# A change to a kernel

A Trainium2 kernel in raw Bass. Each change is traced through the code before it is run; then its result is given, and at the end why.

## The inputs

From the reference program:

~~~python
D_MODEL = 1024
BATCH = 1
SEQ = 512
DEPTH = 1
D_MIX = D_MODEL
RMS_EPS = 1e-6
MLSTM_HEADS = 4
MLSTM_DQK = 128
MLSTM_DV = 128
MLSTM_CHUNK = 64
MLA_HEADS = 4
MLA_Q_RANK = 256
MLA_KV_RANK = 128
MLA_NOPE = 128
MLA_ROPE = 64
MLA_DV = 128
MLA_DQK = MLA_NOPE + MLA_ROPE
ATTN_Q_BLOCK = 128
ROPE_THETA = 10000.0
PEER_HEADS = 8
PEER_N_KEYS = 128
PEER_N_EXPERTS = PEER_N_KEYS * PEER_N_KEYS
PEER_D_KEY = 256
PEER_TOPK = 16
PEER_TOKEN_BLOCK = 128
IN_SPLITS = (
    MLSTM_HEADS * MLSTM_DQK,
    MLSTM_HEADS * MLSTM_DQK,
    MLSTM_HEADS * MLSTM_DV,
    MLSTM_HEADS * MLSTM_DV,
    MLSTM_HEADS,
    MLSTM_HEADS,
    MLA_Q_RANK,
    MLA_KV_RANK,
    MLA_ROPE,
)
D_IN = sum(IN_SPLITS)
kernel_name = 'hybrid_mlstm_mla_peer_layer'
_drawn_inputs = setup_inputs
def setup_inputs(seed: int = 0) -> dict:
    key = jax.random.key(seed)
    ks = jax.random.split(key, 24)
    f32 = jnp.float32
    def normal(k, shape, scale):
        return jax.random.normal(k, shape, f32) * scale
    def gain(k, shape):
        return 1.0 + 0.02 * jax.random.normal(k, shape, f32)
    x = jax.random.normal(ks[0], (BATCH, SEQ, D_MODEL), f32)
    offsets = jax.random.randint(ks[1], (BATCH, 1), 0, 1024, dtype=jnp.int32)
    positions = (offsets + jnp.arange(SEQ, dtype=jnp.int32)[None, :]).astype(jnp.int32)
    return {
        'x': x,
        'positions': positions,
        'attn_norm_g': gain(ks[2], (DEPTH, D_MODEL)),
        'w_in': normal(ks[3], (DEPTH, D_MODEL, D_IN), D_MODEL ** -0.5),
        'b_igate': normal(ks[4], (DEPTH, MLSTM_HEADS), 0.1),
        'b_fgate': jnp.linspace(3.0, 6.0, MLSTM_HEADS, dtype=f32)[None, :] + normal(ks[5], (DEPTH, MLSTM_HEADS), 0.1),
        'mlstm_norm_g': gain(ks[6], (DEPTH, MLSTM_HEADS * MLSTM_DV)),
        'cq_norm_g': gain(ks[7], (DEPTH, MLA_Q_RANK)),
        'w_uq': normal(ks[8], (DEPTH, MLA_Q_RANK, MLA_HEADS * MLA_DQK), MLA_Q_RANK ** -0.5),
        'ckv_norm_g': gain(ks[9], (DEPTH, MLA_KV_RANK)),
        'w_ukv': normal(ks[10], (DEPTH, MLA_KV_RANK, MLA_HEADS * (MLA_NOPE + MLA_DV)), MLA_KV_RANK ** -0.5),
        'q_norm_g': gain(ks[11], (DEPTH, MLA_DQK)),
        'k_norm_g': gain(ks[12], (DEPTH, MLA_DQK)),
        'w_out': normal(ks[13], (DEPTH, D_MIX, D_MODEL), D_MIX ** -0.5),
        'ffn_norm_g': gain(ks[14], (DEPTH, D_MODEL)),
        'peer_w_q': normal(ks[15], (DEPTH, D_MODEL, PEER_HEADS * PEER_D_KEY), D_MODEL ** -0.5),
        'peer_keys_1': normal(ks[16], (DEPTH, PEER_N_KEYS, PEER_D_KEY // 2), (PEER_D_KEY // 2) ** -0.5),
        'peer_keys_2': normal(ks[17], (DEPTH, PEER_N_KEYS, PEER_D_KEY // 2), (PEER_D_KEY // 2) ** -0.5),
        'peer_u': normal(ks[18], (DEPTH, PEER_N_EXPERTS, D_MODEL), D_MODEL ** -0.5),
        'peer_v': normal(ks[19], (DEPTH, PEER_N_EXPERTS, D_MODEL), PEER_HEADS ** -0.5),
    }
def setup_inputs(seed=0):
    import zlib
    import numpy as np
    out = dict(_drawn_inputs(seed))
    spreads = {}
    factors = {'b_igate': 64.0,
     'mlstm_norm_g': 26.317,
     'cq_norm_g': 6.922,
     'ckv_norm_g': 5.536,
     'q_norm_g': 6.882,
     'k_norm_g': 6.886,
     'ffn_norm_g': 8.0}
    for name, (base, spread) in spreads.items():
        noise = np.random.default_rng([zlib.crc32(name.encode()), seed]).standard_normal(out[name].shape)
        drawn = base * np.exp(spread * noise) if base else spread * noise
        out[name] = jnp.asarray(drawn.astype(out[name].dtype))
    for name, factor in factors.items():
        out[name] = (out[name] * factor).astype(out[name].dtype)
    return out
~~~

## The kernel

This version passes the check below. Parts that the changes do not touch are left out, as marked.

~~~python
import itertools
from contextlib import ExitStack
import concourse.bass as bass
import numpy as np
from concourse import mybir
F32 = mybir.dt.float32
F32R = mybir.dt.float32r
I32 = mybir.dt.int32
U32 = mybir.dt.uint32
ALU = mybir.AluOpType
ACT = mybir.ActivationFunctionType
AX_X = mybir.AxisListType.X
P = 128
D = 1024
S = 512
TB = S // P
KD = D // P
# ... lines 18 to 33 left out
NK = 128
# ... lines 35 to 37 left out
TWO_PI = 2.0 * np.pi
# ... lines 39 to 56 left out
E_BLOCKS = NK
GROUP = 4
PAIR = 2 * GROUP
V_RING = 8
GROUPS = E_BLOCKS // GROUP
KEPT = 3
SAVED = E_BLOCKS - KEPT * GROUP
ND = S - P
NE = 32
NA = ND - NE
# ... lines 67 to 69 left out
CHUNKS = NA // CHUNK
BATCH = 4
BATCHES = NA // BATCH
PRE_BODY, PRE_TRIPS = 4, 18
MAIN_BODY, MAIN_TRIPS = 8, 6
# ... lines 75 to 78 left out
PER_BATCH = MAIN_BODY * PER_BLOCK // MAIN_BATCHES
BATCHES_IN = [(2 * j, 2 * j + 1) for j in range(MAIN_BODY)]
PRE = PRE_BODY * PRE_TRIPS
POST = PRE + MAIN_BODY * MAIN_TRIPS
POOL_FIRST, SHARE_FROM = 16, 20
# ... lines 84 to 86 left out
assert E_BLOCKS - POST == 2 * RING and PRE_BODY == RING and MAIN_BODY % RING == 0
assert MAIN_BATCHES * MAIN_TRIPS >= BATCHES > MAIN_BATCHES * (MAIN_TRIPS - 1) and MAIN_BATCHES * BATCH == 2 * CHUNK
EXP_TRIP, TRI_TRIP = PRE_TRIPS - 3, PRE_TRIPS - 2
NORM_AT, TAB_AT = 62, 68
SHARED = list(range(SHARE_FROM, POST, 2))
DOTS = [""] * POST + ["aa"] * 4 + [""] * 4
for _n in range(POST):
    if _n + 2 in SHARED:
        DOTS[_n] = "aa"
for _n in [*range(PRE - 25, PRE, 2), *range(PRE + 1, PRE + 32, 2), PRE + 4, PRE + 14, PRE + 24]:
    DOTS[_n] += "b"
for _n in [*range(PRE - 14, PRE, 4), *range(PRE + 32, POST)]:
# ... lines 99 to 101 left out
for _n in range(POST + 4, E_BLOCKS):
# ... lines 103 to 107 left out
ORDER = [(kind, ALL_DOTS[:x].count(kind)) for x, kind in enumerate(ALL_DOTS)]
def dots_before(n):
    return len("".join(DOTS[:n]))
DOTS_PRE = dots_before(PRE)
GELU_TRIP = 4
ADDS_LEFT = GATHERS - dots_before(E_BLOCKS)
ADD_GROUPS = GROUPS - 2
def adds_of(g):
    return g * ADDS_LEFT // ADD_GROUPS - (g - 1) * ADDS_LEFT // ADD_GROUPS if g <= ADD_GROUPS else 0
assert "b" not in "".join(DOTS[PRE + GELU_TRIP * MAIN_BODY:])
# ... lines 118 to 163 left out
INDEX = {name: n for n, (name, _) in enumerate(JOBS)}
ENGINE_OF = dict(JOBS)
NTH = {name: sum(e == eng for _, e in JOBS[: n + 1]) for n, (name, eng) in enumerate(JOBS)}
# ... lines 167 to 171 left out
def build(nc, a):
    ctx = ExitStack()
    with ctx:
        base = 16512
        def at(name, kb, shape, dt=F32):
            return nc.alloc_sbuf_tensor_at(name, shape, dt, offset=base + int(kb * 1024))
        def sem(name):
            return ctx.enter_context(nc.semaphore(name))
# ... lines 180 to 210 left out
        g_i, g_f, g_tmp, g_F, g_u, g_M = [
            at(n, 186.5 + 2 * i, [H, S]) for i, n in enumerate(("g_i", "g_f", "g_tmp", "g_F", "g_u", "g_M"))]
# ... lines 213 to 247 left out
        wq_raw = [at(f"wq_raw{i}", kb, [P, KD, UNIT]) for i, kb in enumerate((42, 117.5, 106))]
        wq_hi = [at(f"wq_hi{i}", kb, [P, KD, UNIT], F32R) for i, kb in enumerate((126, 66))]
        wq_lo = [at(f"wq_lo{i}", kb, [P, KD, UNIT], F32R) for i, kb in enumerate((194, 74))]
        qryT = at("qryT", 186, [P, 3, S])
        keysT = at("keysT", 206.25, [P, 2, NK])
        best_v = at("best_v", 86, [P, 2, TB, PH, TOPK])
        best_i = at("best_i", 90, [P, 2, TB, PH, TOPK], U32)
        best_tmp = at("best_tmp", 94, [P, 2, NK])
        u_raw = at("u_raw", 118, [P, 4, KD, P])
        u_hi = at("u_hi", 134, [P, 4, KD, P], F32R)
        u_lo = at("u_lo", 54, [P, 4, KD, P], F32R)
        act_out = at("act_out", 104, [P, RING, NA])
        stage = [at(f"stage{i}", kb, [P, NK, CHUNK]) for i, kb in enumerate((38, 150))]
        oh2 = at("oh2", 70, [P, OH_RING, BATCH, NK])
        gate_rows = at("gate_rows", 78, [P, OH_RING, BATCH, NK])
# ... lines 263 to 281 left out
        g1 = at("g1", 103.125, [P, NE])
        fold = at("fold", 203.125, [P, NE])
        acc_b = at("acc_b", 182, [P, D])
        idx0 = at("idx0", 20, [P, SLOTS], I32)
        z0 = at("z0", 20.5, [P, SLOTS])
        g0 = at("g0", 21, [P, SLOTS])
        w0 = at("w0", 21.5, [P, SLOTS])
        ROW_KB = {kb: at(f"rows_{kb}", kb, [P, D]) for kb in (110, 114, 195, 199, 38, 42, 46, 50, 162, 118, 122, 126, 130, 34, 177)}
        WIDE, MAIN, POST_KB, LATE = (110, 114, 195, 199, 38, 42, 46, 50), (110, 114, 195, 199), (162, 110, 114), (118, 122, 126, 130, 34, 177)
        U_WIDE = DOTS_PRE // len(WIDE) * len(WIDE)
        POST_TURNS = 3
        U_LATE = U_DOTS + POST_TURNS * len(POST_KB)
        U_SLOT = [WIDE[s % len(WIDE)] if s < U_WIDE else MAIN[s % len(MAIN)] if s < U_DOTS
                  else POST_KB[(s - U_DOTS) % len(POST_KB)] if s < U_LATE
                  else (LATE + POST_KB)[(s - U_LATE) % (len(POST_KB) + len(LATE))] for s in range(len(ORDER))]
        U_ROWS = len(WIDE)
# ... lines 298 to 304 stand in the diff
        act_in = [at(f"act_in{q}", kb, [P, GROUP, NA]) for q, kb in enumerate((86, 91.5))]
        gates = at("gates", 104, [P, CHUNKS, GROUP, CHUNK])
        gate_pairs = [at(f"gate_pairs{m}", kb, [P, CHUNKS, PAIR, CHUNK]) for m, kb in enumerate((150, 22))]
        w32 = at("w32", 197, [P, GROUP, NA])
        w_hi = [at(f"w_hi{q}", kb, [P, GROUP, NA], F32R) for q, kb in enumerate((186, 166))]
# ... lines 310 to 316 stand in the diff
        x_in = [sem(f"x_in{t}") for t in range(TB)]
        c_in = sem("c_in")
        wi_in = [sem(f"wi_in{i}") for i in range(3)]
        chi_ready = sem("chi_ready")
        clo_ready = sem("clo_ready")
        wihi_ready = sem("wihi_ready")
        wihi_half = sem("wihi_half")
        wilo_ready = sem("wilo_ready")
        hhi_ready = sem("hhi_ready")
        keys_in = sem("keys_in")
        pos_in = sem("pos_in")
        wsmall_in = sem("wsmall_in")
        wout_in = sem("wout_in")
        wohi_ready = sem("wohi_ready")
        wolo_ready = sem("wolo_ready")
        mixhi_ready = sem("mixhi_ready")
# ... lines 333 to 362 left out
        den_ready = sem("den_ready")
        h_scaled = sem("h_scaled")
        h_sq_ready = sem("h_sq_ready")
        h_root = sem("h_root")
        h_normed = sem("h_normed")
        qk_ready = sem("qk_ready")
        pad_ready = sem("pad_ready")
        rowmax_ready = sem("rowmax_ready")
        mixed_ready = sem("mixed_ready")
        x2_ready = sem("x2_ready")
        x2_sq = sem("x2_sq")
        h2_ready = sem("h2_ready")
        h2hi_ready = sem("h2hi_ready")
        h2lo_ready = sem("h2lo_ready")
        gate_pre = sem("gate_pre")
# ... lines 378 to 384 stand in the diff
        z_done = sem("z_done")
        act_ready = sem("act_ready")
        act_saved = [sem(f"act_saved{i}") for i in range(RING)]
        oh_ready = sem("oh_ready")
        oh_square = sem("oh_square")
        oh_scalar = sem("oh_scalar")
        tab_ready = sem("tab_ready")
# ... lines 392 to 398 stand in the diff
        vhi_ready = sem("vhi_ready")
        vlo_ready = sem("vlo_ready")
        w_ready = sem("w_ready")
        whi_ready = sem("whi_ready")
        wlo_ready = sem("wlo_ready")
        y_done = sem("y_done")
        v_done = sem("v_done")
        y_added = sem("y_added")
        idx_ready = sem("idx_ready")
        ug_in = {kb: sem(f"rows_in_{kb}") for kb in ROW_KB}
        g1_in = sem("g1_in")
        yT_ready = sem("yT_ready")
        yT_turned = sem("yT_turned")
        dot_done = sem("dot_done")
        h2_placed = sem("h2_placed")
# ... lines 414 to 431 left out
        def lo_slot(n):
            return n % 4 if n < POST else n % 2
        def wait_ulo(eng, i, base, body):
            if isinstance(i, int):
                n = i * body + base
                if n < POOL_FIRST:
                    eng.wait_ge(ulo_pool, n + 1)
                elif n < SHARE_FROM:
                    eng.wait_ge(ulo_dve, n + 1 - POOL_FIRST)
                elif n in SHARED:
                    eng.wait_ge(ulo_pool, POOL_FIRST + SHARED.index(n) + 1)
                else:
                    eng.wait_ge(ulo_dve, n + 1 - POOL_FIRST - sum(m < n for m in SHARED))
            elif base % 2 == 0:
                eng.wait_ge(ulo_pool, i * (body // 2) + (POOL_FIRST + (base - SHARE_FROM) // 2 + 1))
            else:
                eng.wait_ge(ulo_dve, i * (body // 2) + (SHARE_FROM - POOL_FIRST + (base - SHARE_FROM - 1) // 2 + 1))
# ... lines 449 to 453 left out
        def _(sp):
# ... lines 455 to 475 left out
            for r in range(3, UNITS):
                load_unit(r)
            arrived(sp, ("S", H - 1, TB - 1))
            sp.dma_start(w_out[:], a["w_out"].rearrange("(k p) n -> p k n", p=P)).then_inc(wout_in, 16)
            arrived(sp, ("pv", *attention_units()[-1]))
            sp.dma_start(ffn_gain[:], a["ffn_gain"]).then_inc(gain_in, 16)
            wq_v = a["w_q"].rearrange("(k p) n -> p k n", p=P)
            for h in range(PH):
                if h == 1:
                    sp.wait_ge(mixed_ready, 1)
                if h == 2:
                    arrived(sp, ("out", TB - 1, 1))
                if h >= 3:
                    sp.wait_ge(wqlo_ready, h - 2)
                sp.dma_start(wq_raw[h % 3][:], wq_v[:, :, h * UNIT:(h + 1) * UNIT]).then_inc(wq_in[h % 3], 16)
# ... lines 491 to 515 stand in the diff
                    sp.wait_ge(h2_placed, 1)
# ... lines 517 to 523 stand in the diff
                sp.dma_start(gate_d[:, :, bass.ds(i * 2 + chunk, 1)].rearrange("g p o n t -> p g (o n t)"),
                             stage[chunk][:].rearrange("p (g n) t -> p g (n t)", n=PAIR)).then_inc(gate_saved[chunk], 16)
            def main(i, last=False):
# ... lines 527 to 535 stand in the diff
                        save_gates(i - 1, 1)
            sp.wait_ge(tri_ready, 2 * (TB - 1) + 1)
# ... lines 538 to 551 stand in the diff
                             gate_d[bass.ds(pair, 1)].rearrange("o p c n t -> (o p) (c n t)")
                             ).then_inc(pairs_in[m], 16)
            def half_pair(pair, half):
# ... lines 555 to 581 stand in the diff
                    if not isinstance(p, int) or p + 2 >= KEPT:
                        load_act(p + (2 - KEPT), r % 2)
                if r % 2 == 0:
                    if not isinstance(p, int) or p + 4 < GROUPS:
                        load_pair(pair, (r // 2 + 1) % 2)
                    elif p + 3 < GROUPS:
# ... lines 588 to 600 stand in the diff
                for r in range(4):
                    second(i * 4 + r, r, i * 2 + r // 2)
            for p in range(GROUPS - 4, GROUPS):
                second(p, p % 4, p // 2)
            sp.wait_ge(dot_done, GATHERS)
            sp.dma_start(a["out"][0:P, :], x_res[:, 0, :]).then_inc(out_saved, 16)
            for o in range(6):
                half, t = o // 3, 1 + o % 3
                ds = slice(half * 512, (half + 1) * 512)
                sp.wait_ge(y_added, o + 1)
                sp.dma_start(a["out"][t * P:(t + 1) * P, ds], x_res[:, t, ds]).then_inc(out_saved, 16)
            sp.wait_ge(out_saved, 16 * 7)
        @block.gpsimd
        def _(pool):
            def split_unit(r):
                pool.wait_ge(wihi_ready, r + 1)
                if r == 0:
                    pool.wait_ge(wihi_half, 1)
                nc.gpsimd.tensor_tensor(wi_lo[:, r % 2, :, :], wi_raw[:, r % 3, :, :],
                                        wi_hi[:, r % 2, :, :].bitcast(F32), ALU.subtract).then_inc(wilo_ready, 1)
# ... lines 621 to 648 left out
            def split_out(k):
                pool.wait_ge(wohi_ready, k + 1)
                nc.gpsimd.tensor_tensor(wo_lo[:, k, :], w_out[:, k, :], wo_hi[k].bitcast(F32),
                                        ALU.subtract).then_inc(wolo_ready, 1)
# ... lines 653 to 661 left out
            for h in range(PH):
                pool.wait_ge(wqhi_ready, h + 1)
                nc.gpsimd.tensor_tensor(wq_lo[h % 2][:], wq_raw[h % 3][:], wq_hi[h % 2][:].bitcast(F32),
                                        ALU.subtract).then_inc(wqlo_ready, 1)
            def split_u(n):
# ... lines 667 to 669 left out
                nc.gpsimd.tensor_tensor(u_lo[:, n % 4, :, :], u_raw[:, n % 4, :, :],
                                        u_hi[:, n % 4, :, :].bitcast(F32), ALU.subtract).then_inc(ulo_pool, 1)
            v_flat = a["v"].rearrange("n p d -> (n p) d")
            def gather_u(s):
# ... lines 674 to 684 left out
                if s == U_LATE:
                    pool.wait_ge(z_done, E_BLOCKS)
                at_x = idx0[:, x:x + 1] if kind in "av" else idx1[:, x:x + 1]
                nc.gpsimd.indirect_dma_start(
                    ROW_KB[U_SLOT[s]][:], None, a["u"] if kind in "ab" else v_flat,
                    bass.IndirectOffsetOnAxis(ap=at_x, axis=0)).then_inc(ug_in[U_SLOT[s]], 16)
# ... lines 691 to 705 left out
        def _(act):
# ... lines 707 to 711 left out
            def copy(out, src):
                return nc.scalar.activation(out, src, ACT.Copy)
# ... lines 714 to 723 left out
            for k in range(KD):
                act.wait_ge(xT_in[k], 16)
                nc.scalar.activation(hT_hi[:, k, :], xT[:, k, :], ACT.Copy,
# ... lines 727 to 737 left out
            for t in range(TB):
                emptied(act, ("c", t))
                for x, (c0, c1) in enumerate(((N_Q, N_KV), (N_KV, N_KR), (N_KR, NW))):
# ... lines 741 to 769 left out
            def take_v(i, t):
                j = ("mv", i, t)
                arrived(act, j)
                free(nc.scalar.activation(v_aug[:, t, 2 * i:2 * i + 2, 0:DH],
                                          bank(j)[:, 0:UNIT].rearrange("p (h d) -> p h d", h=2), ACT.Copy,
# ... lines 775 to 814 left out
            for n in range(len(units) + LAG_T):
# ... lines 816 to 820 left out
                if n >= LAG_T:
# ... lines 822 to 827 left out
                    free(nc.scalar.activation(pT[:, (n - LAG_T) % 3, 0:w], bank(j)[:, 0:w], ACT.Copy), j)
# ... lines 829 to 838 left out
            for k in range(KD):
                j = ("mT", k)
                arrived(act, j)
                if k < H:
                    nc.scalar.activation(mix_hi[:, k, :], bank(j), ACT.Copy,
                                         scale=vecs[:, V_ML + k:V_ML + k + 1]).then_inc(mixhi_ready, 1)
                else:
                    nc.scalar.activation(mix_hi[:, k, :], bank(j), ACT.Copy).then_inc(mixhi_ready, 1)
            def take_h2(t):
                for i in range(2):
                    j = ("h2T", t, i)
                    arrived(act, j)
                    nc.scalar.activation(h2_hi[:, 4 * i:4 * i + 4, t * P:(t + 1) * P],
                                         bank(j).rearrange("p (k t) -> p k t", k=4), ACT.Copy
# ... lines 853 to 856 left out
                    arrived(act, ("qry", h - 2, 1))
                copy(wq_hi[h % 2][:], wq_raw[h % 3][:]).then_inc(wqhi_ready, 1)
            for t in range(TB):
                if t:
                    take_h2(t - 1)
                act.wait_ge(x2_ready, 2 * t + 2)
                if t == 3:
                    act.wait_ge(h2x_saved, 16)
                nc.scalar.activation(h2_nat[:, H2_SLOT[t], :], x_res[:, t, :], ACT.Square,
                                     accum_out=stat[:, 10, t:t + 1]).then_inc(x2_sq, 1)
                act.wait_ge(x2_sq, t + 1)
                root(stat[:, 11, t:t + 1])
                if t == 1:
                    act.wait_ge(mixed_ready, 1)
                    round_q(0)
            take_h2(TB - 1)
# ... lines 873 to 879 stand in the diff
                    act.wait_ge(z_done, n - 3)
                nc.scalar.activation(u_hi[:, j % 4, :, :], u_raw[:, j % 4, :, :], ACT.Copy).then_inc(uhi_ready, 1)
            for h in range(PH):
                for s in range(2):
                    j = ("qry", h, s)
                    n = 2 * h + s
                    arrived(act, j)
                    if n >= 4:
                        arrived(act, ("s12", (n - 3) // 2, 1))
                    free(copy(qryT[:, n % 3, :], bank(j)), j)
                if h + 2 < PH:
                    round_q(h + 2)
                if h == PH - 2:
                    round_u(0, 0, True)
            for n in range(1, LEAD):
# ... lines 895 to 897 left out
            nc.scalar.activation(h2_first, h2_nat[:, 0, :], ACT.Copy).then_inc(h2_placed, 1)
            def gelu(n, j, first=False):
                act.wait_ge(z_done, n + 1)
                if isinstance(n, int) and n >= SAVED:
                    nc.scalar.activation(act_kept[:, n - SAVED, :], ps[:, j % Z_BANKS, 0:NA], ACT.Gelu
# ... lines 903 to 906 left out
                nc.scalar.activation(act_out[:, j % RING, :], ps[:, j % Z_BANKS, 0:NA], ACT.Gelu).then_inc(act_ready, 1)
            def trip(i, exp_after=None):
                for j in range(PRE_BODY):
                    n = i * PRE_BODY + j
                    round_u(n + LEAD, j + LEAD, isinstance(n, int) and n + LEAD < RING)
                    gelu(n, j, isinstance(i, int) and i == 0)
# ... lines 913 to 916 left out
            with act.Fori(1, EXP_TRIP) as i:
                trip(i)
            trip(EXP_TRIP, exp_after=1)
            with act.Fori(EXP_TRIP + 1, PRE_TRIPS) as i:
                trip(i)
            round_u(PRE + LEAD, LEAD)
            act.wait_ge(dot_done, U_WIDE)
            def take_gates(i, b, first):
# ... lines 925 to 927 left out
                nc.scalar.activation(staged_at(b), gate_bank(b).rearrange("p w n -> p n w"), ACT.Copy).then_inc(gate_staged, 1)
            def token(i, b, w):
                return i * (MAIN_BATCHES * BATCH) + (b * BATCH + w + NE)
            def one_hot(i, b):
                slot, m = b % OH_RING, i * (MAIN_BATCHES // 2) + (b // 2)
                for w in range(BATCH):
                    at_t = tab[:, 2, bass.ds(token(i, b, w), 1)]
# ... lines 935 to 941 left out
            def main(i, first=False, last=False):
                for j in range(MAIN_BODY):
                    n = i * MAIN_BODY + (PRE + j)
                    if not last or i * MAIN_BATCHES + 2 * j < BATCHES:
                        take_gates(i, 2 * j, first)
                    if not last or i * MAIN_BATCHES + 2 * j + 3 < BATCHES:
                        one_hot(i, 2 * j + 3)
                    round_u(n + LEAD + 1, j + LEAD + 1)
                    gelu(n, j)
                    if not last or i * MAIN_BATCHES + 2 * j + 1 < BATCHES:
                        take_gates(i, 2 * j + 1, first)
                    if isinstance(i, int) and i == GELU_TRIP and j == 2:
                        act.wait_ge(dot_done, dots_before(PRE + GELU_TRIP * MAIN_BODY))
                        nc.scalar.activation(z1[:], z1[:], ACT.Gelu).then_inc(z1_ready, 1)
            main(0, True)
            with act.Fori(1, GELU_TRIP) as i:
                main(i)
# ... lines 959 to 966 stand in the diff
                    act.wait_ge(v_done, (g - 1) * GROUP)
                nc.scalar.activation(w_hi[q][:], w32[:], ACT.Copy).then_inc(whi_ready, 1)
            def round_group(g, q, turn, first=False):
                round_v(q * GROUP, turn)
                round_w(g, q, first)
                for j in range(1, GROUP):
                    round_v(q * GROUP + j, turn)
            for j in range(2 * RING):
                n = POST + j
                if n + LEAD + 1 < E_BLOCKS:
                    round_u(n + LEAD + 1, j + LEAD + 1)
                gelu(n, j)
                if j in (2, 3):
                    for b in range(2 * j - 4, 2 * j - 2):
                        round_v(b, 0)
# ... lines 982 to 986 left out
            act.wait_ge(z_done, E_BLOCKS)
            round_group(1, 1, 0, True)
            with act.Fori(1, GROUPS // 2) as i:
# ... lines 990 to 995 left out
        def _(dve):
# ... lines 997 to 1022 left out
            for k in range(KD):
                dve.wait_ge(hhi_ready, k + 1)
                nc.vector.scalar_tensor_tensor(
                    out=hT_lo[:, k, :], in0=xT[:, k, :], scalar=vecs[:, V_ATT + k:V_ATT + k + 1],
                    in1=hT_hi[:, k, :].bitcast(F32), op0=ALU.mult, op1=ALU.subtract).then_inc(hlo_ready, 1)
# ... lines 1028 to 1030 left out
            nc.vector.tensor_tensor(c_lo[:], c_raw[:], c_hi[:].bitcast(F32), ALU.subtract).then_inc(clo_ready, 1)
# ... lines 1032 to 1057 left out
            step(nc.vector.scalar_tensor_tensor(out=g_f[:], in0=g_f[:], scalar=0.0, in1=g_tmp[:],
                                                op0=ALU.min, op1=ALU.subtract))
# ... lines 1060 to 1065 left out
            step(nc.vector.tensor_tensor(g_u[:], g_i[:], g_F[:], ALU.subtract))
# ... lines 1067 to 1080 left out
            step(nc.vector.tensor_scalar(ang[:, 1, :, :], ang[:, 1, :, :], MAGIC, None, ALU.subtract))
            settle()
            c1 = 6.28125
            c2 = float(np.float32(np.round((TWO_PI - c1) * 2**20) / 2**20))
# ... lines 1085 to 1089 left out
            pi = float(np.float32(3.1415925))
# ... lines 1091 to 1134 left out
            for x, x_nat in enumerate((q_nat, k_nat)):
# ... lines 1136 to 1143 left out
                nc.vector.tensor_tensor(r1, r1, rtmp[:, 0, :, :, :], ALU.subtract).then_inc(qk_ready, 1)
# ... lines 1145 to 1164 left out
                dve.sem_inc(freed["D"], 1)
# ... lines 1166 to 1221 left out
            for k in range(KD):
# ... lines 1223 to 1225 left out
                if k < H:
                    free(nc.vector.scalar_tensor_tensor(
                        out=mix_lo[:, k, :], in0=bank(j), scalar=vecs[:, V_ML + k:V_ML + k + 1], in1=hi,
                        op0=ALU.mult, op1=ALU.subtract), j)
                else:
                    free(nc.vector.tensor_tensor(mix_lo[:, k, :], bank(j), hi, ALU.subtract), j)
            def take_h2(t):
                for i in range(2):
# ... lines 1234 to 1236 left out
                    nc.vector.tensor_tensor(h2_lo[part], bank(j).rearrange("p (k t) -> p k t", k=4),
                                            h2_hi[part].bitcast(F32), ALU.subtract).then_inc(h2lo_ready, 1)
                    dve.wait_ge(h2lo_ready, 2 * t + i + 1)
                    dve.sem_inc(freed["D"], 1)
# ... lines 1241 to 1250 left out
                    dve.sem_inc(freed["D"], 1)
# ... lines 1252 to 1260 left out
            for h in range(PH):
                for i in range(2):
                    j = ("s12", h, i)
                    arrived(dve, j)
                    for tt in range(2):
                        t = 2 * i + tt
                        sc = [bank(j)[:, (2 * tt + s) * NK:(2 * tt + s + 1) * NK] for s in range(2)]
# ... lines 1268 to 1282 left out
                    dve.sem_inc(freed["D"], 1)
            def choose(t):
                step(nc.vector.tensor_scalar(pay_f[:, 0, :, :], best_i[:, 0, t, :, :], float(NK), None, ALU.mult))
# ... lines 1286 to 1318 left out
                nc.vector.tensor_tensor(sc_v[:, t, :, :], sc_v[:, t, :, :], bc(tops[:], 2, TOPK), ALU.subtract
                                        ).then_inc(gate_pre, 1)
                for hh in range(2):
                    hs = slice(hh * PH // 2, (hh + 1) * PH // 2)
                    step(nc.vector.tensor_tensor(picked[:], bc(pay[:, hs, :], 2, TOPK), bc(sc_f[:, hs, :], 3, CAND),
                                                 ALU.subtract))
# ... lines 1325 to 1341 left out
                step(nc.vector.tensor_scalar(e_i[:, 2, :, :], e_i[:, 0, :, :], NK - 1, None, ALU.bitwise_and))
# ... lines 1343 to 1349 left out
            def split_u(n):
                dve.wait_ge(uhi_ready, n + 1)
                if n >= POST + 2:
                    dve.wait_ge(z_done, n - 1)
                nc.vector.tensor_tensor(u_lo[:, lo_slot(n), :, :], u_raw[:, n % 4, :, :],
                                        u_hi[:, n % 4, :, :].bitcast(F32), ALU.subtract).then_inc(ulo_dve, 1)
# ... lines 1356 to 1407 left out
            for n in range(POOL_FIRST - 2, PRE):
# ... lines 1409 to 1422 left out
            def one_hots(n):
# ... lines 1424 to 1427 left out
                if n % 2 == 0:
                    nc.vector.tensor_tensor(oh2[:, slot, :, :], bc(iota, 1, BATCH),
                                            bc(tab[:, 2, t0:t0 + BATCH], 2, NK), ALU.is_equal).then_inc(oh_ready, 1)
                for t in range(t0, t0 + BATCH):
                    w = t - t0
                    nc.vector.tensor_scalar(gate_rows[:, slot, w, :], iota, tab[:, 1, t:t + 1], tab[:, 0, t:t + 1],
                                            ALU.is_equal, ALU.mult).then_inc(oh_ready, 1)
            one_hots(0)
            one_hots(1)
            for i in range(MAIN_TRIPS):
                for j in range(MAIN_BODY):
                    splits_and_dots(PRE + i * MAIN_BODY + j)
                    for n in range(2):
                        if i * MAIN_BATCHES + 2 * j + 2 + n < BATCHES:
                            one_hots(i * MAIN_BATCHES + 2 * j + 2 + n)
# ... lines 1443 to 1449 stand in the diff
                    dve.wait_ge(wlo_ready, g)
                    m, half = divmod(g - 1, 2)
                    dve.wait_ge(pairs_in[m % 2], m // 2 * 16 + 16)
                    gate = gate_pairs[m % 2][:, :, half * GROUP:(half + 1) * GROUP, :]
                else:
                    dve.wait_ge(gates_in, 16)
                    gate = gates[:]
                if g < KEPT:
                    n0 = SAVED + g * GROUP
                    acts = act_kept[:, g * GROUP:(g + 1) * GROUP, :]
                    dve.wait_ge(act_ready, n0 + GROUP)
                else:
                    acts = act_in[g % 2][:]
                    dve.wait_ge(actg_in[g % 2], ((g - KEPT) // 2) * 16 + 16)
                nc.vector.tensor_tensor(
# ... lines 1465 to 1467 left out
            def split_w(g):
                dve.wait_ge(whi_ready, g + 1)
                nc.vector.tensor_tensor(w_lo[g % 2][:], w32[:], w_hi[g % 2][:].bitcast(F32),
                                        ALU.subtract).then_inc(wlo_ready, 1)
# ... lines 1472 to 1474 left out
            post_dots(POST)
            split_u(POST + 2)
            post_dots(POST + 1)
            split_u(POST + 3)
            post_dots(POST + 2)
            split_v(0)
            split_v(1)
            split_u(POST + 4)
            post_dots(POST + 3)
# ... lines 1484 to 1486 left out
            split_u(POST + 5)
            weights(0)
            post_dots(POST + 4)
            split_u(POST + 6)
            split_w(0)
            post_dots(POST + 5)
            split_u(POST + 7)
            weights(1)
            post_dots(POST + 6)
            post_dots(POST + 7)
            for g in range(1, GROUPS):
# ... lines 1498 to 1501 left out
                split_v(g * GROUP)
# ... lines 1503 to 1505 left out
                split_v(g * GROUP + 1)
                add(2)
                split_v(g * GROUP + 2)
                if g + 1 < GROUPS:
                    weights(g + 1)
                add(3)
                split_v(g * GROUP + 3)
# ... lines 1513 to 1519 left out
        def _(pe):
# ... lines 1521 to 1553 left out
            for n, (ready, x, wi) in enumerate(first):
# ... lines 1555 to 1576 left out
            for w, j in enumerate((("gi",), ("gf",))):
# ... lines 1578 to 1582 left out
            for w, name in enumerate(("mq", "mk")):
# ... lines 1584 to 1608 left out
            for w, name in enumerate(("mv", "mo")):
                if w:
# ... lines 1611 to 1613 left out
                    for x, row in enumerate((g_u, g_f)):
# ... lines 1615 to 1659 left out
            for n in range(len(units) + LAG_V):
                if LAG_T <= n < len(units) + LAG_T:
# ... lines 1662 to 1664 left out
                    for kb in range(t + 1):
                        last = nc.tensor.transpose(o[:, kb * P:(kb + 1) * P],
                                                   p_nat[:, (n - LAG_T) % 3, kb * P:(kb + 1) * P], ident)
# ... lines 1668 to 1674 left out
                if n >= LAG_V:
# ... lines 1676 to 1678 left out
                    for kb in range(t + 1):
                        last = mm(o[:, 0:DH], pT[:, (n - LAG_V) % 3, kb * P:(kb + 1) * P], kv_nat[:, kb, h, 1, :],
                                  start=kb == 0, stop=kb == t)
# ... lines 1682 to 1720 left out
            for h in range(PH):
# ... lines 1722 to 1725 left out
                for i in range(2):
                    o = start(("s12", h, i))
                    for tt in range(2):
                        for s in range(2):
                            c0 = (2 * tt + s) * NK
                            t = 2 * i + tt
                            last = mm(o[:, c0:c0 + NK], qryT[:, (2 * h + s) % 3, t * P:(t + 1) * P],
# ... lines 1733 to 1737 left out
            def first_product(n, j, i, base, body, lo_ring=4, first=False, between=()):
# ... lines 1739 to 1741 left out
                o = ps[:, j % Z_BANKS, 0:NA]
                for m in range(PER_BLOCK):
# ... lines 1744 to 1749 left out
                    if m == PER_BLOCK - 1:
                        last.then_inc(z_done, 1)
# ... lines 1752 to 1755 left out
            for n in range(SHARE_FROM):
# ... lines 1757 to 1759 left out
            with pe.Fori(SHARE_FROM // PRE_BODY, TRI_TRIP) as i:
                for j in range(PRE_BODY):
                    first_product(i * PRE_BODY + j, j, i, j, PRE_BODY)
            for n in range(TRI_TRIP * PRE_BODY, PRE):
                if n == (TRI_TRIP + 1) * PRE_BODY - 2:
# ... lines 1765 to 1781 left out
            def main(i, first=False, last=False):
                for j in range(MAIN_BODY):
# ... lines 1784 to 1786 left out
                    first_product(i * MAIN_BODY + (PRE + j), j, i, PRE + j, MAIN_BODY, between=between)
            main(0, True)
            with pe.Fori(1, MAIN_TRIPS - 1) as i:
                main(i)
            main(MAIN_TRIPS - 1, last=True)
            for n in range(POST, E_BLOCKS):
                first_product(n, n, 0, n, 1, lo_ring=2)
            def turn(half, chunks):
# ... lines 1795 to 1801 left out
            def product(b, x, g, q, c, start=False, stop=False):
                ds = slice(c * P, (c + 1) * P)
                y = ps[:, Y_BANKS[c], NE:ND]
                j = x % GROUP
                mm(y, v_hi[x][:, ds], w_hi[q][:, j, :], start=start, stop=False)
                mm(y, v_hi[x][:, ds], w_lo[q][:, j, :], start=False, stop=False)
                return mm(y, v_lo[x][:, ds], w_hi[q][:, j, :], start=False, stop=stop)
            def second(g, q, first=False):
                pe.wait_ge(wlo_ready, g + 1)
                for j in range(GROUP):
                    b, x = g * GROUP + j, q * GROUP + j
                    pe.wait_ge(vlo_ready, b + 1)
                    for c in range(KD):
                        if first and j == 0 and c == 4:
                            pe.wait_ge(dot_done, U_DOTS)
                        if first and j == 0 and c == 6:
                            pe.wait_ge(act_ready, E_BLOCKS)
                        end = product(b, x, g, q, c, start=first and j == 0)
                    end.then_inc(v_done, 1)
            def second_last(g, q):
                pe.wait_ge(wlo_ready, g + 1)
                pe.wait_ge(vlo_ready, (g + 1) * GROUP)
                for c in range(KD):
                    if c == 6:
                        turn(0, range(4))
                    if c == 7:
                        turn(1, (4, 5))
                    for j in range(GROUP):
                        end = product(g * GROUP + j, q * GROUP + j, g, q, c, stop=j == GROUP - 1)
                    end.then_inc(y_done, 1)
                turn(1, (6, 7))
# ... lines 1833 to 1835 left out
            with pe.Fori(1, GROUPS // 2 - 1) as i:
                for q in range(2):
                    second(i * 2 + q, q)
            second(GROUPS - 2, 0)
# ... lines 1840 to 1842 left out
            second_last(GROUPS - 1, 1)
def kernel(x, positions, attn_norm_g, w_in, b_igate, b_fgate, mlstm_norm_g, cq_norm_g, w_uq, ckv_norm_g,
           w_ukv, q_norm_g, k_norm_g, w_out, ffn_norm_g, peer_w_q, peer_keys_1, peer_keys_2, peer_u, peer_v):
    import numpy as np
# ... lines 1847 to 1849 left out
    def col(v):
        return np.asarray(v).reshape(-1, P).T
    def rows(v):
        return np.broadcast_to(np.asarray(v).reshape(1, -1), (P, np.asarray(v).size))
    r = np.arange(P)
    inv_freq = (np.float32(10000.0) ** (-np.arange(0, ROPE, 2, dtype=np.float32) / np.float32(ROPE)))
    first = np.array([at0 + (a - a0) * n for a0, na, n, at0 in RUNS for a in range(a0, a0 + na)])
    at_pair = (PACK * np.concatenate([first, np.arange(TOPK)])).astype(np.float32)
    consts = np.concatenate([
        np.eye(P, dtype=np.float32),
        np.broadcast_to(r.astype(np.float32), (P, P)),
        np.where(r[:, None] <= r[None, :], 0.0, NEG).astype(np.float32),
        np.where(r[None, :] <= r[:, None], 0.0, NEG).astype(np.float32),
        np.broadcast_to(inv_freq.astype(np.float32), (P, HALF)),
        rows(q_norm_g), rows(k_norm_g), rows(at_pair)], axis=1)
    head_rows = np.zeros((H, H, P), np.float32)
    for h in range(H):
        head_rows[h, h, :] = 1.0
    biases = np.zeros((P, 2), np.float32)
    biases[:H, 0] = np.asarray(b_igate)[0]
    biases[:H, 1] = np.asarray(b_fgate)[0]
    vecs = np.concatenate([col(attn_norm_g), col(mlstm_norm_g), col(cq_norm_g),
                           col(ckv_norm_g), biases], axis=1)
    arrays = {
        "x": np.asarray(x)[0],
        "xT": np.asarray(x)[0].reshape(S, KD, P).transpose(2, 1, 0),
        "positions": np.asarray(positions).reshape(TB, P).T,
        "consts": consts,
        "vecs": vecs,
        "head_rows": head_rows,
        "ffn_gain": rows(ffn_norm_g),
        "w_in": np.asarray(w_in)[0],
        "w_uq": np.asarray(w_uq)[0],
        "w_ukv": np.asarray(w_ukv)[0],
# ... lines 1884 to 1892 stand in the diff
    aps = {k: nc.dram_tensor("in_" + k, v.shape, mybir.dt.from_np(v.dtype), kind="ExternalInput").ap()
           for k, v in arrays.items()}
    aps["out"] = nc.dram_tensor("y", (S, D), mybir.dt.float32, kind="ExternalOutput").ap()
    build(nc, aps)
    res = run_bass_kernel_spmd(nc, [{"in_" + k: v for k, v in arrays.items()}], core_ids=[0])
    return res.results[0]["y"].reshape(1, S, D)
~~~

## The check

Each version is built for the chip and then run in the instruction-level simulator with its race detector on. The run must end, and the outputs must be finite and agree with the reference within bounds. A version can fail by a data race, a semaphore race, a deadlock, NaN or inf, wrong values, a read of memory that it has not written, or a refusal by the build. The simulator fills memory that was never written with NaN and refuses most reads of bytes that still belong to an earlier tile.

## Change 1, to the kernel above

~~~diff
--- before.py
+++ after.py
@@ -298,7 +298,8 @@
         U_NTH = [U_SLOT[:s].count(U_SLOT[s]) for s in range(len(ORDER))]
         U_BEFORE = [max([x for x in range(s) if U_SLOT[x] == U_SLOT[s]], default=None) for s in range(len(ORDER))]
         V_KB = (62, 66, 38, 42, 46, 50, 54, 58)
-        v_raw = [at(f"v_raw{x}", kb, [P, D]) for x, kb in enumerate(V_KB)]
+        v_pairs = [at(f"v_pairs{m}", kb, [P, 2, D]) for m, kb in enumerate(V_KB[::2])]
+        v_raw = [v_pairs[x // 2][:, x % 2, :] for x in range(V_RING)]
         v_lo = [at(f"v_lo{x}", kb, [P, D], F32R) for x, kb in enumerate(V_KB)]
         v_hi = [at(f"v_hi{x}", kb, [P, D], F32R) for x, kb in enumerate((70, 74, 78, 82, 134, 138, 142, 146))]
         act_kept = at("act_kept", 86, [P, KEPT * GROUP, NA])
@@ -310,7 +311,7 @@
         w_lo = [at(f"w_lo{q}", kb, [P, GROUP, NA], F32R) for q, kb in enumerate((191.5, 171.5))]
         yT = at("yT", 86, [P, KD, ND])
         h2_first = ps[:, 2:4, :].rearrange("p b d -> p (b d)")
-        act_d = nc.dram_tensor("act_scratch", [E_BLOCKS, P, NA], F32).ap()
+        act_d = nc.dram_tensor("act_scratch", [GROUPS, P, GROUP, NA], F32).ap()
         h2x_d = nc.dram_tensor("h2x_scratch", [NE, D], F32).ap()
         gate_d = nc.dram_tensor("gate_scratch", [NK // PAIR, P, CHUNKS, PAIR, CHUNK], F32).ap()
         consts_in = sem("consts_in")
@@ -378,7 +379,7 @@
         gate_exp = sem("gate_exp")
         tri_ready = sem("tri_ready")
         triT_done = sem("triT_done")
-        u_in = [sem(f"u_in{i}") for i in range(4)]
+        u_in = [sem(f"u_in{m}") for m in range(2)]
         uhi_ready = sem("uhi_ready")
         ulo_pool = sem("ulo_pool")
         ulo_dve = sem("ulo_dve")
@@ -392,7 +393,7 @@
         gate_done = sem("gate_done")
         gate_staged = sem("gate_staged")
         gate_saved = [sem(f"gate_saved{i}") for i in range(2)]
-        v_in = [sem(f"v_in{x}") for x in range(V_RING)]
+        v_in = [sem(f"v_in{m}") for m in range(V_RING // 2)]
         actg_in = [sem(f"actg_in{i}") for i in range(2)]
         gates_in = sem("gates_in")
         pairs_in = [sem(f"gate_pairs_in{m}") for m in range(2)]
@@ -491,25 +492,25 @@
                 if h == 1:
                     sp.wait_ge(h2_ready, 2)
                     sp.dma_start(h2x_d, h2_nat[0:NE, H2_SLOT[1], :]).then_inc(h2x_saved, 16)
-            def load_u(n, j):
-                sp.dma_start(u_raw[:, j % 4, :, :],
-                             a["uT"][bass.ds(n, 1)].rearrange("o p k e -> (o p) k e")).then_inc(u_in[j % 4], 16)
+            def load_u(pair, m):
+                sp.dma_start(u_raw[:, 2 * m:2 * m + 2, :, :].rearrange("p n k e -> p (n k e)"),
+                             a["uT"][bass.ds(pair, 1)].rearrange("o p n k e -> (o p) (n k e)")).then_inc(u_in[m], 16)
             sp.wait_ge(wqlo_ready, PH)
-            load_u(0, 0)
             arrived(sp, ("qry", PH - 2, 1))
-            for j in range(1, 4):
-                load_u(j, j)
-            def save_act(n, j):
+            for m in range(2):
+                load_u(m, m)
+            def save_act(n, j, g):
                 sp.wait_ge(act_ready, n + 1)
-                sp.dma_start(act_d[bass.ds(n, 1)].rearrange("o p t -> (o p) t"),
+                sp.dma_start(act_d[bass.ds(g, 1), :, j % GROUP, :].rearrange("o p t -> (o p) t"),
                              act_out[:, j % RING, :]).then_inc(act_saved[j % RING], 16)
             def pre(i):
                 for j in range(PRE_BODY):
                     n = i * PRE_BODY + j
                     wait_ulo(sp, i, j, PRE_BODY)
-                    load_u(n + 4, j)
+                    if j % 2:
+                        load_u(i * (PRE_BODY // 2) + (j + 3) // 2, j // 2)
                     if not (isinstance(n, int) and n < 2):
-                        save_act(n - 2, j + 2)
+                        save_act(n - 2, j + 2, i * (PRE_BODY // GROUP) + (j - 2) // GROUP)
             for i in range(SHARE_FROM // PRE_BODY):
                 pre(i)
                 if i == 0:
@@ -517,7 +518,7 @@
                     sp.wait_ge(h2x_saved, 16)
                     for x in range(P // NE):
                         sp.dma_start(h2x[x * NE:(x + 1) * NE, :], h2x_d).then_inc(h2x_in, 16)
-            with sp.Fori(SHARE_FROM // PRE_BODY, PRE_TRIPS) as i:
+            for i in range(SHARE_FROM // PRE_BODY, PRE_TRIPS):
                 pre(i)
             def save_gates(i, chunk):
                 sp.wait_ge(gate_staged, i * MAIN_BATCHES + (chunk + 1) * CHUNK // BATCH)
@@ -527,9 +528,10 @@
                 for j in range(MAIN_BODY):
                     n = i * MAIN_BODY + (PRE + j)
                     wait_ulo(sp, i, PRE + j, MAIN_BODY)
-                    load_u(n + 4, j)
+                    if j % 2:
+                        load_u(i * (MAIN_BODY // 2) + (PRE + j + 3) // 2, j % 4 // 2)
                     if not isinstance(n, int) or n - 2 < SAVED:
-                        save_act(n - 2, j + 2)
+                        save_act(n - 2, j + 2, i * (MAIN_BODY // GROUP) + (PRE + j - 2) // GROUP)
                     if j == MAIN_BODY // 2 + 1 and not last:
                         save_gates(i, 0)
                     if j == 1 and not (isinstance(i, int) and i == 0):
@@ -538,14 +540,14 @@
             for y in range(P // NE):
                 sp.dma_start(g1[y * NE:(y + 1) * NE, :], tri[0:NE, 0, 0, y * NE:(y + 1) * NE]).then_inc(g1_in, 16)
             main(0)
-            with sp.Fori(1, MAIN_TRIPS - 1) as i:
+            for i in range(1, MAIN_TRIPS - 1):
                 main(i)
             main(MAIN_TRIPS - 1, last=True)
-            def load_v(n, x):
-                sp.dma_start(v_raw[x][:], a["v"][bass.ds(n, 1)].rearrange("o p d -> (o p) d")
-                             ).then_inc(v_in[x], 16)
+            def load_v(pair, m):
+                sp.dma_start(v_pairs[m][:].rearrange("p n d -> p (n d)"),
+                             a["v_pairs"][bass.ds(pair, 1)].rearrange("o p n d -> (o p) (n d)")).then_inc(v_in[m], 16)
             def load_act(g, q):
-                sp.dma_start(act_in[q][:], act_d[bass.ds(g * GROUP, GROUP)].rearrange("n p t -> p n t")
+                sp.dma_start(act_in[q][:], act_d[bass.ds(g, 1)].rearrange("o p n t -> (o p) n t")
                              ).then_inc(actg_in[q], 16)
             def load_pair(pair, m):
                 sp.dma_start(gate_pairs[m][:].rearrange("p c n t -> p (c n t)"),
@@ -555,27 +557,23 @@
                 return gate_d[pair, :, :, half * GROUP:(half + 1) * GROUP, :].rearrange("p c n t -> p c (n t)")
             def post_load_u(n):
                 wait_ulo(sp, 0, n, 1)
-                load_u(n + 4, n % 4)
+                wait_ulo(sp, 0, n + 1, 1)
+                load_u((n + 4) // 2, n % 4 // 2)
+            save_gates(MAIN_TRIPS - 1, 0)
             post_load_u(POST)
-            save_gates(MAIN_TRIPS - 1, 0)
-            post_load_u(POST + 1)
             sp.wait_ge(z_done, POST)
-            for b in range(2):
-                load_v(SAVED + b, b)
+            load_v(SAVED // 2, 0)
             post_load_u(POST + 2)
             for q in range(RING):
                 sp.wait_ge(act_saved[q], 16 * SAVED // RING)
             sp.wait_ge(gate_saved[1], 16 * (CHUNKS // 2))
             sp.wait_ge(gate_saved[0], 16 * (CHUNKS + 1) // 2)
             sp.dma_start(gates[:].rearrange("p c n t -> p c (n t)"), half_pair(SAVED // PAIR, 1)).then_inc(gates_in, 16)
-            post_load_u(POST + 3)
-            for b in range(2, 4):
-                load_v(SAVED + b, b)
+            load_v(SAVED // 2 + 1, 1)
             load_pair(NK // PAIR - 1, 0)
-            for b in range(4, V_RING):
-                if b >= V_RING - 2:
-                    sp.wait_ge(z_done, E_BLOCKS - V_RING + 1 + b)
-                load_v(SAVED + b, b)
+            load_v(SAVED // 2 + 2, 2)
+            sp.wait_ge(z_done, E_BLOCKS)
+            load_v(SAVED // 2 + 3, 3)
             def second(p, r, pair):
                 if not isinstance(p, int) or p + 2 < GROUPS:
                     sp.wait_ge(w_ready, p + 1)
@@ -588,13 +586,14 @@
                         m = (r // 2 + 1) % 2
                         sp.dma_start(gate_pairs[m][:, :, 0:GROUP, :].rearrange("p c n t -> p c (n t)"),
                                      half_pair(SAVED // PAIR, 0)).then_inc(pairs_in[m], 16)
-                for j in range(GROUP):
+                for j in range(0, GROUP, 2):
                     b = p * GROUP + (j + V_RING)
                     if isinstance(p, int) and b >= E_BLOCKS:
                         continue
-                    sp.wait_ge(v_done, p * GROUP + (j + 1))
-                    n = SAVED + b if isinstance(p, int) and b < E_BLOCKS - SAVED else b - (E_BLOCKS - SAVED)
-                    load_v(n, r % 2 * GROUP + j)
+                    sp.wait_ge(v_done, p * GROUP + (j + 2))
+                    n = p * 2 + (j + V_RING) // 2
+                    n = n + SAVED // 2 if isinstance(p, int) and b < E_BLOCKS - SAVED else n + (SAVED - E_BLOCKS) // 2
+                    load_v(n, r % 2 * 2 + j // 2)
             for p in range(4):
                 second(p, p, p // 2)
             with sp.Fori(1, GROUPS // 4 - 1) as i:
@@ -873,7 +872,7 @@
             arrived(act, ("out", TB - 1, 1))
             round_q(1)
             def u_arrived(n, j):
-                act.wait_ge(u_in[j], n // 4 * 16 + 16 if isinstance(n, int) else (n - j) * 4 + 16)
+                act.wait_ge(u_in[j % 4 // 2], n // 4 * 16 + 16 if isinstance(n, int) else (n - j) * 4 + 16)
             def round_u(n, j, first=False):
                 u_arrived(n, j % 4)
                 if not first:
@@ -959,8 +958,8 @@
             main(GELU_TRIP)
             main(MAIN_TRIPS - 1, last=True)
             def round_v(x, turn):
-                act.wait_ge(v_in[x], turn * 16 + 16)
-                nc.scalar.activation(v_hi[x][:], v_raw[x][:], ACT.Copy).then_inc(vhi_ready, 1)
+                act.wait_ge(v_in[x // 2], turn * 16 + 16)
+                nc.scalar.activation(v_hi[x][:], v_raw[x], ACT.Copy).then_inc(vhi_ready, 1)
             def round_w(g, q, first=False):
                 act.wait_ge(w_ready, g + 1)
                 if not first:
@@ -1443,7 +1442,7 @@
             def split_v(b):
                 dve.wait_ge(vhi_ready, b + 1)
                 x = b % V_RING
-                nc.vector.tensor_tensor(v_lo[x][:], v_raw[x][:], v_hi[x][:].bitcast(F32), ALU.subtract
+                nc.vector.tensor_tensor(v_lo[x][:], v_raw[x], v_hi[x][:].bitcast(F32), ALU.subtract
                                         ).then_inc(vlo_ready, 1)
             def weights(g):
                 if g:
@@ -1884,9 +1883,10 @@
         "w_out": np.asarray(w_out)[0],
         "w_q": np.asarray(peer_w_q)[0],
         "keysT": np.stack([np.asarray(peer_keys_1)[0].T, np.asarray(peer_keys_2)[0].T], axis=1),
-        "uT": np.asarray(peer_u)[0].reshape(NK, NK, KD, P).transpose(0, 3, 2, 1),
+        "uT": np.asarray(peer_u)[0].reshape(NK // 2, 2, NK, KD, P).transpose(0, 4, 1, 3, 2),
         "u": np.asarray(peer_u)[0],
         "v": np.asarray(peer_v)[0].reshape(NK, NK, D),
+        "v_pairs": np.asarray(peer_v)[0].reshape(NK // 2, 2, NK, D).transpose(0, 2, 1, 3),
     }
     arrays = {k: np.ascontiguousarray(v) for k, v in arrays.items()}
     nc = bacc.Bacc("TRN2", target_bir_lowering=False, num_devices=1)
~~~

### Trace

1. The diff, in order.
   - `v_pairs[m]` [P, 2, D] at kb 62, 38, 46, 54 replaces eight `v_raw` tiles; `v_raw[x]` becomes a view.
   - `act_d` becomes [GROUPS, P, GROUP, NA].
   - `u_in` goes from 4 to 2 semaphores, `v_in` from 8 to 4.
   - `load_u` fetches two blocks. `save_act` takes a group index. `pre` loads at odd j.
   - The SP `Fori` loops of `pre` and `main` become Python loops.
   - `main` loads at odd j. `load_v` and `load_act` are reshaped.
   - The post section is reordered, and `second` loads pairs.
   - `u_arrived`, `round_v` and `split_v` are re-indexed.
   - Host arrays: `uT` is re-laid out and `v_pairs` is new.

2. Sizes. PRE = 72, POST = 120, RING = 4, SAVED = 116, BATCHES = 88, MAIN_BATCHES = 16, CHUNKS = 11. A `v_pairs` tile is 8 KiB: 62–70, 38–46, 46–54, 54–62. These halves are the old `V_KB` addresses 62, 66, 38, 42, 46, 50, 54, 58, in slot order. `v_lo[x]` still sits exactly on `v_raw[x]`, so the subtract stays element for element in place. No byte is added to SBUF.

3. Host layout. `reshape(NK // 2, 2, NK, KD, P).transpose(0, 4, 1, 3, 2)` gives pair, p, n, k, e, which is what `"o p n k e -> (o p) (n k e)"` reads and what `u_raw[:, 2m:2m+2]` holds. `v_pairs` gives pair, p, n, d, matching its tile. `a["v"]` stays for `v_flat`. The operands are plain DMAs with partitions in dim 0.

4. Do the u pair indices and slots agree? `pre`: i=0, j=1 gives pair 2 into m=0 (blocks 4,5, slots 0,1); j=3 gives pair 3, m=1. i=17, j=3 gives 34+3=37, blocks 74,75, slots 2,3. `main`: i=0, j=1 gives 76//2=38, m=0, blocks 76,77; i=5, j=7 gives 20+41=61, blocks 122,123, m=1. Post: pair 62 into m=0 and pair 63 into m=1. Every block is loaded once, and block n lands in slot n%4.

5. Is a u slot overwritten early? The load at odd j covers slots of n-1 and n; `wait_ulo` runs on every j, so both splits are awaited. A split waits on `uhi_ready`, so ScalarE's read is covered too. `post_load_u` has its own two waits, for 120/121 and for 122/123. The unrolled `wait_ulo` takes the integer branch: n=21 gives 21+1-16-1=5, and the register formula for base 1 in `pre` (i=5) gives 10+(4+(1-20-1)//2+1)=5. Equal.

6. Semaphore counts for u. `u_in[m]` gains 16 per pair; block 5 waits 5//4*16+16=32 on `u_in[0]`, after pairs 0 and 2. With a register n, `(n - j) * 4 + 16` is the same value since j is already mod 4. A second DMA on the same semaphore is issued only after both blocks of the first were split, so the Trainium skill's warning about two DMAs in flight sharing a semaphore (DMA page) does not bite.

7. First loads. Block 0's load now comes after `arrived(sp, ("qry", PH - 2, 1))`. `u_raw` 118–134 overlaps `wq_raw1` (117.5–125.5), covered by `wqlo_ready` = 8, and `wq_hi0` (126–134), last used by h=6, covered by that arrival. Can ScalarE's `round_u(0, 0, True)` block it? ScalarE itself has already passed ("qry", 6, 1) there, so no cycle.

8. Can pair loads deadlock the main section? Block n+3 (n odd) now needs `ulo(n)` as well as `ulo(n-1)`. `ulo(n)` needs `u_hi(n)`, rounded several steps before, and a free lo slot. SP also performs `save_act(n-3)` first, whose gelu precedes the rounding of n+3. Before that rounding ScalarE has taken, while batches remain, the first gate batch of its step, whose one-hots VectorE issues after its earlier splits. The body of `splits_and_dots` and `LEAD` are left out; the printed order gives no cycle.

9. `save_act`. n-2 with j+2: i=0, j=2 writes act_d[0, :, 0]; i=1, j=0 has (0-2)//4=-1, group 0, column 2, block 2. Main i=0, j=0: group 70//4=17, column 2, block 70. The last is block 115, group 28, column 3. Groups 0 to 28 are fully written, and each ring slot is saved 29 times, 464 = 16*116/4, the value awaited before `load_act`. The read `act_d[ds(g,1)]` arrives as p, n, t in the `act_in` shape.

10. Post section on SP. `save_gates(5, 0)` now precedes `post_load_u(120)`. It needs `gate_staged` 80+8=88, reached in ScalarE's `main(5)` at j=3. Blocks 120–123 were already requested, so ScalarE can reach 88 without pair 62. `post_load_u(122)` awaits `ulo(123)`, which needs `z_done` 122. VectorE issues `split_u(POST + 3)` before `split_v(0)`, and blocks 120 and 121 need only data already loaded. ScalarE's rounding of 126 already waits for `z_done` 123, so the new wait's need of `z_done` 122 is no stronger there.

11. Initial v loads. Pair 0 (62–70) is over `u_lo` slots 2,3, last used by 118 and 119; `z_done` 120 precedes it. Pairs 1 and 2 (38–54) are over `stage[0]`; `gate_saved[0]` 96 (6 saves) precedes both. Pair 3 (54–62) is over `u_lo` slots 0,1; the new `z_done` 128 covers both. Does that wait close a loop? Every u load is queued earlier, and so are the gates for `weights(0)`, so PE reaches 128 independently.

12. Recycled v pairs. p=0, j=0: n=4+58=62, blocks 124,125, slot pair 0; j=2: 63 into pair 1. p=1, j=0: 6-6=0 into pair 2. p=29, j=2: 58+5-6=57 into r=1, pair 3, blocks 114,115. The wait `v_done >= p*4 + j + 2` covers both blocks of the pair: for p=29, j=2 it is 120, reached by `second(29)`. p=30 and 31 are skipped. `v_hi` reuse is ordered through the same load. `round_v` waits turn*16+16 on `v_in[x // 2]`, one increment of 16 per turn.

13. Weighing. The riskiest new access is the pair load over two u slots, closed by `wait_ulo` on both blocks; next is v pair 3 over the post `u_lo` slots, closed by `sp.wait_ge(z_done, E_BLOCKS)`. The indices, counts and layouts traced agree. The remaining doubt is a cycle through the left-out splits and gathers. The forecast is that the version passes.

Verdict before the run: it passes the check (chance of passing: 88 in 100).

### Result

The version passed the check. It also gave the right result on a Trainium2 chip.

## Why change 1 passed

A near version failed with a data race:

~~~text
RaceCondition: Single-core race (core 0)
WRITE(u_raw_121) without proper synchronization with prior op READ(u_raw_121) which is Pool instruction #64, but this WRITE is only synchronized with Pool instructions through #55. The current op is SDMA packets on HWDGE queue of SP (qSPDynamicHW) engines 0,1,2,3,4,5,6,7,8,9,10,11,12,13,14,15 (#74 on engine 0).
Prior Instruction I-954 :  PL TensorTensor wait:S[uhi_ready]>=21 out=[dt.float32r@u_lo_123_set:[[4096, 128], [1, 1024]]] in=[dt.float32@u_raw_121_set:[[4096, 128], [1, 1024]], dt.float32@u_hi_122_set:[[4096, 128], [1, 1024]]] op=AluOpType.subtract  update:S[ulo_pool]++1
[cut]
~~~

From that version to this one:

~~~diff
--- before.py
+++ after.py
@@ -507,6 +507,6 @@
                 for j in range(PRE_BODY):
                     n = i * PRE_BODY + j
+                    wait_ulo(sp, i, j, PRE_BODY)
                     if j % 2:
-                        wait_ulo(sp, i, j, PRE_BODY)
                         load_u(i * (PRE_BODY // 2) + (j + 3) // 2, j // 2)
                     if not (isinstance(n, int) and n < 2):
@@ -519,5 +519,5 @@
                     for x in range(P // NE):
                         sp.dma_start(h2x[x * NE:(x + 1) * NE, :], h2x_d).then_inc(h2x_in, 16)
-            with sp.Fori(SHARE_FROM // PRE_BODY, PRE_TRIPS) as i:
+            for i in range(SHARE_FROM // PRE_BODY, PRE_TRIPS):
                 pre(i)
             def save_gates(i, chunk):
@@ -528,6 +528,6 @@
                 for j in range(MAIN_BODY):
                     n = i * MAIN_BODY + (PRE + j)
+                    wait_ulo(sp, i, PRE + j, MAIN_BODY)
                     if j % 2:
-                        wait_ulo(sp, i, PRE + j, MAIN_BODY)
                         load_u(i * (MAIN_BODY // 2) + (PRE + j + 3) // 2, j % 4 // 2)
                     if not isinstance(n, int) or n - 2 < SAVED:
@@ -541,5 +541,5 @@
                 sp.dma_start(g1[y * NE:(y + 1) * NE, :], tri[0:NE, 0, 0, y * NE:(y + 1) * NE]).then_inc(g1_in, 16)
             main(0)
-            with sp.Fori(1, MAIN_TRIPS - 1) as i:
+            for i in range(1, MAIN_TRIPS - 1):
                 main(i)
             main(MAIN_TRIPS - 1, last=True)
@@ -557,4 +557,5 @@
                 return gate_d[pair, :, :, half * GROUP:(half + 1) * GROUP, :].rearrange("p c n t -> p c (n t)")
             def post_load_u(n):
+                wait_ulo(sp, 0, n, 1)
                 wait_ulo(sp, 0, n + 1, 1)
                 load_u((n + 4) // 2, n % 4 // 2)
~~~

The easiest place to break is the pair load over two `u_raw` slots whose readers sit on different engines. From block 20 up to `POST`, even blocks are split by Pool (`ulo_pool`) and odd ones by VectorE (`ulo_dve`). At n = 21 `wait_ulo` waits only for `ulo_dve` 5, which says nothing about block 20 in slot 0. The passing version calls `wait_ulo(sp, i, j, PRE_BODY)` on every j, so at n = 20 SP has also waited for `ulo_pool` 17 before the load at j = 1 overwrites slots 0 and 1.

The near version had that wait only under `if j % 2:`. Its message names a Pool subtract with `uhi_ready` >= 21, which is block 20, reading `u_raw` while an SP DMA writes it. The same hole stood in `main`. Below block 16 a wait on the later Pool split covers the earlier one, and blocks 16 to 19 are all VectorE, so the race starts at 20. The message names that Pool read and the SP queue; that the write is the n = 21 load is likely.

The rule is from the code and message: a wait on one engine's counter does not order another engine's read, unless the counting engine had waited for that read, directly or through other engines' waits, by the time it issued the counted instruction, as each split waits for ScalarE's rounding through `uhi_ready`.

The trace in hindsight. Step 5 decided the case: it noted that "`wait_ulo` runs on every j, so both splits are awaited", and its recount holds (21+1-16-1 = 5, and 10-5 = 5). It did not spell out that consecutive blocks count on different semaphores, which is why one wait is not enough. Steps 8 and 10 rested on left-out `LEAD`, `splits_and_dots` and gather lines for the absence of a cycle; the pass settles that doubt for the simulator, and the separate chip run gave the right result. Steps 9, 11 and 12 recount correctly: 464, 96, and v pairs 62, 63, 0 and 57.

To carry over. When several loads are merged into one, check that the issuing queue has waited for the last reader of every slot it overwrites, on that reader's own semaphore or on one whose increment comes after that read, above all where slots alternate between engines.
